# Hybrid attention and pooling transformer layer with squared-ReLU feed-forward and gate

A Trainium2 kernel in Tile, and a series of changes to it. Each change is traced through the code, then its result is given.

The kernel runs one layer over 1024 tokens of width 1024: layer norm, attention heads and window pooling, output projection, a squared-ReLU feed-forward and a gated embedding, with residual norms between them. Each operand of `mm3` is split into a high and a low F32R part, and `mm3` adds three matmuls per product into a PSUM bank. The feed-forward uses seven products `p1` to `p7` on quarter matrices instead of eight, so sums and differences of quarters are prepared on VectorE and GpSimd while ScalarE copies the high parts. SBUF and PSUM tiles share slots by tag (`ra`, `at`, `K`, `X`, `b0` to `b6`), and spilled values go through DRAM tiles. The framework derives every semaphore from tile accesses, and inside `tc.manual_schedule` the named engines keep the order of the code.

## The inputs

The reference program's inputs, by name, type and shape:

~~~text
x: float32 [1, 1024, 1024]
p: float32 [1, 1, 1024, 256]
emb_ln_g: float32 [1024]
emb_ln_b: float32 [1024]
w_in: float32 [1, 1024, 2048]
attn_out_g: float32 [1, 512]
w_pool: float32 [1, 4, 128, 128]
pool_scale: float32 [1, 512]
w_out: float32 [1, 1024, 1024]
ln1_g: float32 [1, 1024]
ln1_b: float32 [1, 1024]
w_up: float32 [1, 1024, 4096]
w_down: float32 [1, 4096, 1024]
ln2_g: float32 [1, 1024]
ln2_b: float32 [1, 1024]
w_ple: float32 [1, 256, 1024]
w_ple_gate: float32 [1, 1024, 1024]
ln3_g: float32 [1, 1024]
ln3_b: float32 [1, 1024]
~~~

## The kernel

This version passes the check below. Parts that the changes do not touch are left out, as marked.

~~~python
from contextlib import ExitStack
import concourse.bass as bass
import concourse.tile as tile
from concourse import mybir
from concourse.masks import make_identity
from concourse._compat import with_exitstack
F32 = mybir.dt.float32
F32R = mybir.dt.float32r
AF = mybir.ActivationFunctionType
ALU = mybir.AluOpType
AX = mybir.AxisListType
PSUM = bass.MemoryType.PSUM
DRAM = bass.MemoryType.DRAM
P = 128
S = 1024
D = 1024
NT = S // P
NK = D // P
CH = 512
NH = 8
HD = 64
FF = 4096
NF = FF // P
WINDOWS = (2, 4, 8, 16)
PAD = 16
ALPHA = float(2 ** 0.25)
LN_EPS = 1e-5
RMS_EPS = 1e-6
@with_exitstack
def hymba_layer(ctx: ExitStack, tc: tile.TileContext, x, p, emb_g, emb_b, w_in, attn_g, w_pool,
# ... lines 31 to 33 left out
    V, A, G, T = nc.vector, nc.scalar, nc.gpsimd, nc.tensor
# ... lines 35 to 37 left out
    const = ctx.enter_context(tc.tile_pool(name="const", bufs=1))
    small = ctx.enter_context(tc.tile_pool(name="small", bufs=4))
    sb = ctx.enter_context(tc.tile_pool(name="sb", bufs=1))
    pspool = ctx.enter_context(tc.tile_pool(name="ps", bufs=1, space=PSUM))
    dram = ctx.enter_context(tc.tile_pool(name="dram", bufs=1, space=DRAM))
    BUFS = {"X": 8, "K": 14, "ra": 6, "at": 4, "VS": 3, "DG": 1, "wr": 2, "wt": 4}
    def slot(tag, name, dt=F32):
        return sb.tile([P, 1024], dt, name=name, tag=tag, bufs=BUFS[tag])
    def big(name):
        return sb.tile([P, 2048], F32R, name=name, tag="X", bufs=BUFS["X"])
    def bank(tag, name="bk"):
        return pspool.tile([P, CH], F32, name=name, tag=tag, bufs=2)
    def split(src, h, l, eng=None):
        A.copy(out=h, in_=src)
        (eng or V).tensor_tensor(out=l, in0=src, in1=h.bitcast(F32), op=ALU.subtract)
    def mm3(ps, lh, ll, rh, rl, start, stop, **kw):
        T.matmul(ps, lhsT=lh, rhs=rh, start=start, stop=False, **kw)
        T.matmul(ps, lhsT=lh, rhs=rl, start=False, stop=False, **kw)
        T.matmul(ps, lhsT=ll, rhs=rh, start=False, stop=stop, **kw)
    def load(dst, src):
        nc.sync.dma_start(out=dst, in_=src)
    def load_split(src, h, l, shape=None, eng=None, raw=None):
        raw = slot("wr", "wraw") if raw is None else raw
        load(raw.rearrange(*shape[:1], **shape[1]) if shape else raw, src)
        split(raw, h, l, eng)
    def load_rows(tag, vec, name):
        t = slot(tag, name)
        load(t, vec.unsqueeze(0).broadcast_to([P, D]))
        return t
    def col_block(w, c0):
        h, l = slot("wt", "wh", F32R), slot("wt", "wl", F32R)
        sh = ("p (k c) -> p k c", dict(c=P))
        load_split(w[:, c0:c0 + P].rearrange("(k p) c -> p k c", p=P), h, l, sh)
        return h.rearrange(sh[0], **sh[1]), l.rearrange(sh[0], **sh[1])
    def norm_stats(src, tag="", st=None):
        if st is None:
            st = small.tile([P, 2, 6], F32, name="st", tag="st" + tag)
            for n in range(2):
                V.bn_stats(out=st[:, n, :], in_=src[:, n * CH:(n + 1) * CH])
        mv = small.tile([P, 2], F32, name="mv", tag="mv" + tag)
        V.bn_aggr(out=mv, in_=st)
        var = small.tile([P, 1], F32, name="var", tag="var" + tag)
        V.tensor_scalar_add(out=var, in0=mv[:, 1:2], scalar1=LN_EPS)
        rs = small.tile([P, 1], F32, name="rs", tag="rs" + tag)
        G.tensor_tensor(out=rs, in0=var, in1=mhalf[:, 0:1], op=ALU.pow)
        return mv, rs
    def norm_apply(src, dst, g, b, stats, done=None):
        mv, rs = stats
        parts = [slice(0, CH), slice(CH, D)] if done else [slice(0, D)]
        for cs in parts:
            V.scalar_tensor_tensor(out=dst[:, cs], in0=src[:, cs], scalar=mv[:, 0:1],
                                   in1=g[:, cs], op0=ALU.subtract, op1=ALU.mult)
        for cs in parts:
            V.scalar_tensor_tensor(out=dst[:, cs], in0=dst[:, cs], scalar=rs, in1=b[:, cs],
                                   op0=ALU.mult, op1=ALU.add)
            if done:
                done(cs)
    def layer_norm(src, dst, g, b, tag="", st=None, done=None):
        norm_apply(src, dst, g, b, norm_stats(src, tag, st), done)
    def transposed(src, tags, k0, n):
        tp = bank(tags, "tp")
        for j in range(n):
            T.transpose(tp[:, j * P:(j + 1) * P], src[:, (k0 + j) * P:(k0 + j + 1) * P], ident)
        return tp[:, 0:n * P].rearrange("p (k t) -> p k t", t=P)
    ident = const.tile([P, P], F32, name="ident")
    make_identity(nc, ident)
    mhalf = const.tile([P, 16], F32, name="mhalf")
    V.memset(mhalf, -0.5)
    rc = const.tile([P, 16], F32, name="rc")
    for i in range(16):
        V.memset(rc[:, i:i + 1], 1.0 / (i + 1))
    hm = const.tile([P, 2], F32, name="hm")
# ... lines 110 to 112 left out
    eps = const.tile([P, 1], F32, name="eps")
    V.memset(eps, RMS_EPS)
    osc = const.tile([P, NK], F32, name="osc")
    xspill = dram.tile([NT, P, D], F32, name="xspill")
    xh = [[big("xh").rearrange("p (k t) -> p k t", t=CH) for _ in range(2)] for _ in range(2)]
    xl = [[big("xl").rearrange("p (k t) -> p k t", t=CH) for _ in range(2)] for _ in range(2)]
    def x_ap(parts, k, c):
        return parts[c][k // 4][:, k % 4, :]
# ... lines 121 to 124 left out
    vspill = dram.tile([NT, P, D], F32, name="vspill")
    mspill = dram.tile([NK, P, S], F32, name="mspill")
    def fetch0(i):
        xt[i] = slot("K", "xt")
        load(xt[i], x[i * P:(i + 1) * P, :])
    def fetch_wv(kk):
        load_split(w_in[kk * 256:(kk + 1) * 256, 1024:1536]
                   .rearrange("(k p) c -> p k c", p=P), *wv[kk],
                   ("p (k c) -> p k c", dict(c=CH)), G if kk else V)
    def norm0(i):
        xn[i] = slot("K", "xn")
        layer_norm(xt[i], xn[i], g0, b0)
        ts = slice(i % 4 * P, (i % 4 + 1) * P)
        for q in range(2):
            tp = transposed(xn[i], "b4", 4 * q, 4)
            split(tp, xh[i // 4][q][:, :, ts], xl[i // 4][q][:, :, ts])
    def values(i):
        ts = slice(i % 4 * P, (i % 4 + 1) * P)
        pv = bank("b0", "pv")
        for k in range(NK):
            wh, wl = wv[k // 2]
            cs = slice(k % 2 * CH, (k % 2 + 1) * CH)
            mm3(pv, x_ap(xh, k, i // 4)[:, ts], x_ap(xl, k, i // 4)[:, ts], wh[:, cs], wl[:, cs],
                k == 0, k == NK - 1)
        vst = slot("ra", "vst", F32R)
        parts = vst.rearrange("p (h w d) -> p h w d", w=2, d=HD)
        split(pv.rearrange("p (h d) -> p h d", d=HD), parts[:, :, 0, :], parts[:, :, 1, :])
        load(vspill[i], vst.bitcast(F32))
    class Stream:
        def __init__(self):
            self.parts, self.names, self.due, self.rate = [], [], 0.0, 0.0
        def add(self, steps, name=None):
            self.parts.append(steps)
            self.names.append(name)
        def run(self, n):
            while n > 0 and self.parts:
                if next(self.parts[0], None) is None:
                    self.parts.pop(0)
                    self.names.pop(0)
                else:
                    n -= 1
        def share(self, amount):
            self.due += amount * self.rate
            self.run(int(self.due))
            self.due -= int(self.due)
        def until(self, name):
            while name in self.names:
                self.run(1)
        def finish(self):
            self.run(1 << 30)
# ... lines 175 to 181 left out
    def fetch(c0):
        if c0 not in loaded:
            loaded[c0] = col_block(w_in, c0)
    def proj_chunk(c0, c, evacuate):
        fetch(c0)
        wh, wl = loaded[c0]
        pq = bank("b0", "pq")
        for k in range(NK):
            mm3(pq, wh[:, k, :], wl[:, k, :], x_ap(xh, k, c), x_ap(xl, k, c),
                k == 0, k == NK - 1)
            if k == 1 and blocks.index(c0) + 1 < len(blocks):
                fetch(blocks[blocks.index(c0) + 1])
            if k == NK - 1:
                evacuate(slice(c * CH, (c + 1) * CH), pq)
            yield True
    def queries_keys(pr):
        t = {}
        def q_out(cs, pq):
            if "qs" not in t:
                t["qs"] = [slot("K", "qs", F32R) for _ in range(2)]
            for j in range(2):
                r, r2, qs = rows[j], rows[1 - j], t["qs"][j]
                A.copy(out=qs[r, cs], in_=pq[r])
                V.tensor_tensor(out=qs[r2, cs], in0=pq[r], in1=qs.bitcast(F32)[r, cs],
                                op=ALU.subtract)
# ... lines 207 to 222 left out
    def head_parts(t, j):
        return t["qs"][j], t["kh"][j], t["kl"][j]
    pspill = dram.tile([NT, P, D], F32, name="pspill")
# ... lines 226 to 249 left out
    def leave_embed(i):
        load(pspill[i], embedded[i])
# ... lines 252 to 254 left out
    def leave0(i):
        load(xspill[i], xn[i])
# ... lines 257 to 297 left out
    RATES = (0.37, 0.6)
    AHEAD = 3
    def head_values(pr, j):
        vs, h = slot("VS", "vs", F32R), 2 * pr + j
        load(vs.bitcast(F32).rearrange("p (t d) -> p t d", d=P),
             vspill[:, :, h * P:(h + 1) * P].rearrange("t p d -> p t d"))
        return vs.rearrange("p (t d) -> p t d", d=P)
    class Tile:
        def __init__(self, pr, j, t):
            self.pr, self.j, self.t, self.n = pr, j, t, (t + 1) * P
# ... lines 308 to 346 left out
    def gather(k):
# ... lines 348 to 354 left out
        ob = small.tile([HD, 2 * P], F32, name="ob", bufs=2)
# ... lines 356 to 360 left out
    def rms_square(pr):
        sq[pr] = slot("ra", "sq")
        A.activation(out=sq[pr], in_=oraw[pr], func=AF.Square)
    def rms_stats(pr):
        pm = bank("b6", "pm")[:, 0:2 * NT]
        for i in range(NT):
            T.matmul(pm[:, 2 * i:2 * i + 2], lhsT=sq[pr][:, i * P:(i + 1) * P], rhs=hm,
                     start=True, stop=True)
        rs = small.tile([P, 2 * NT], F32, name="rms", bufs=2)
        A.activation(out=rs, in_=pm, func=AF.Identity, bias=eps)
        G.tensor_tensor(out=rs, in0=rs, in1=mhalf, op=ALU.pow)
        ms[pr] = slot("K", "ms")
        G.tensor_copy(out=ms[pr].rearrange("p (n d) -> p n d", d=HD),
                      in_=rs.unsqueeze(2).broadcast_to([P, 2 * NT, HD]))
    def rms_apply(pr, c):
        cs = slice(c * CH, (c + 1) * CH)
        pb = bank("b6", "pb")
        for i in range(4):
            T.transpose(pb[:, i * P:(i + 1) * P],
                        ms[pr][:, (4 * c + i) * P:(4 * c + i + 1) * P], ident)
        V.scalar_tensor_tensor(out=oraw[pr][:, cs], in0=oraw[pr][:, cs],
                               scalar=osc[:, pr:pr + 1], in1=pb, op0=ALU.mult, op1=ALU.mult)
        if pr < 3 and c:
            load(mspill[pr], oraw[pr])
    pooled = {}
    def pool_steps(g):
        t = {}
        def u_out(cs, pq):
            if not t:
                t["h"], t["l"] = slot("K", "uh", F32R), slot("K", "ul", F32R)
            split(pq, t["h"][:, cs], t["l"][:, cs])
        return [proj_chunk(1536 + g * P, c, u_out) for c in range(2)] + [pool_group(g, t)]
    def pool_group(g, t):
        uh, ul = t["h"], t["l"]
        w = WINDOWS[g]
        wpr = small.tile([P, P], F32, name="wpr", bufs=1)
        load(wpr, w_pool[g])
        wph = small.tile([P, P], F32R, name="wph", bufs=1)
        wpl = small.tile([P, P], F32R, name="wpl", bufs=1)
# ... lines 400 to 416 left out
        e = small.tile([P, 16], F32, name="e", bufs=2)
# ... lines 418 to 462 left out
    NG = NF // 2
    korder = (7, 6, 5, 4, 0, 1, 2, 3)
    def mix(k):
        both = big("mix")
        mixh[k], mixl[k] = both[:, 0:S], both[:, S:2 * S]
        raw = pooled[0] if k == 4 else oraw[3] if k == 3 else None
        if raw is None:
            raw = slot("K", "mraw")
            load(raw, mspill[k])
        split(raw, mixh[k], mixl[k])
    OPS = {"p1": ("a11", "b11"), "p2": ("a12", "b21"), "p3": ("s4", "b22"), "p4": ("a22", "t4"),
           "p5": ("s1", "t1"), "p6": ("s2", "t2"), "p7": ("s3", "t3")}
    L, R = slice(0, CH), slice(CH, S)
    def tt(eng, o, i0, i1, op=ALU.subtract):
        eng.tensor_tensor(out=o, in0=i0, in1=i1, op=op)
    xb = {}
    def x_pair(name):
        xb[name] = [[slot("K", name + w, F32R).rearrange("p (k t) -> p k t", t=CH)
                     for _ in range(2)] for w in "hl"]
    def x_op(name, k):
        h, l = xb[name]
        if name[0] == "t":
            return h[:, k, :], l[:, k, :]
        return h[k // 2][:, k % 2, :], l[k // 2][:, k % 2, :]
    def x_split(name, tp, ts):
        h, l = xb[name]
        for m in range(2):
            split(tp[:, 2 * m:2 * m + 2, :], h[m][:, :, ts], l[m][:, :, ts])
    xval = {}
    tokens = "p (k t) -> p k t"
    def normed(i, tps):
        t = i % 4
        ts = slice(t * P, (t + 1) * P)
        xval[i] = slot("ra" if i < 6 else "K", "xval")
        if i < 4:
            for cs, name, tp in zip((L, R), ("b11", "b21"), tps):
                A.copy(out=xval[i][:, cs].rearrange(tokens, t=P), in_=tp)
                x_split(name, tp, ts)
            return
        x_sum("t1", t, tps)
        x_sum("t2", t, tps)
        if i < 6:
            x_split("b22", tps[1], ts)
    def x_sum(name, t, tps=None, eng=V):
        b11, b21, t1, t2 = [xval[i][:, cs] for i in (t, t + 4) for cs in (L, R)]
        v = lambda u: u.rearrange(tokens, t=P)
        if name == "t1":
            tt(V, v(t1), tps[0], v(b11))
        elif name == "t2":
            tt(V, v(t2), tps[1], v(t1))
        elif name == "t3":
            tt(eng, b11, t2, b11)
        else:
            tt(eng, b21, b21, t2)
    def x_part(name, t):
        if name not in xb:
            xb[name] = [big(name + w).rearrange(tokens, t=CH) for w in "hl"]
        b11, b21, t1, t2 = [xval[i][:, cs] for i in (t, t + 4) for cs in (L, R)]
        ts = slice(t * P, (t + 1) * P)
        val = {"t1": t1, "t2": t2, "t3": b11, "t4": b21}[name].rearrange(tokens, t=P)
        return val, xb[name][0][:, :, ts], xb[name][1][:, :, ts]
    def x_high(name, *ts):
        for t in ts:
            val, h, l = x_part(name, t)
            A.copy(out=h, in_=val)
    def x_low(name, *ts, eng=V):
        for t in ts:
            val, h, l = x_part(name, t)
            tt(eng, l, val, h.bitcast(F32))
    wraw, wop = {}, {}
    def up_load(g, f):
        wraw[g, f] = slot("DG" if f else "wr" if g else "VS", "uraw")
        load(wraw[g, f].rearrange("p (k c) -> p k c", c=P),
             w_up[:, (2 * g + f) * P:(2 * g + f + 1) * P].rearrange("(k p) c -> p k c", p=P))
    def up_high(g, names, val, tag):
        h, l = slot(tag, "uh", F32R), slot(tag, "ul", F32R)
        A.copy(out=h, in_=val)
        for name, cs in zip(names, (L, R)):
            wop[g, name] = h[:, cs], l[:, cs]
        return lambda eng=V: tt(eng, l, val, h.bitcast(F32))
    lows = {}
    def up_first_high(g, tag="at"):
        lows[g, 0] = up_high(g, ("a11", "a12"), wraw[g, 0], tag)
    def up_s21(g):
        r1, r2 = wraw[g, 0], wraw[g, 1]
        s21 = wraw[g, 2] = slot("VS" if g else "wr", "s21")
        tt(V, s21[:, R], r2[:, L], r2[:, R], ALU.add)
        tt(V, s21[:, L], s21[:, R], r1[:, L])
    def up_s21_high(g):
        lows[g, 1] = up_high(g, ("s2", "s1"), wraw[g, 2], "wt")
    def up_s3(g):
        tt(V, wraw[g, 1][:, L], wraw[g, 0][:, L], wraw[g, 1][:, L])
    def up_s3_high(g):
        lows[g, 2] = up_high(g, ("s3", "a22"), wraw[g, 1], "wt")
    def up_s4(g):
        tt(V, wraw[g, 0][:, R], wraw[g, 0][:, R], wraw[g, 2][:, L])
    def up_s4_high(g):
        both = slot("VS", "s4", F32R)
        wop[g, "s4"] = both[:, L], both[:, R]
        val = wraw[g, 0][:, R]
        A.copy(out=both[:, L], in_=val)
        lows[g, 3] = lambda: tt(V, both[:, R], val, both.bitcast(F32)[:, L])
    hspill = dram.tile([NG, P, 7 * CH], F32, name="hspill")
    tspill = dram.tile([NG, P, 4 * CH], F32, name="tspill")
    rspill = dram.tile([NT, P, D], F32, name="rspill")
    dsum = {}
    def down_fetch(g):
        dsum[g] = [slot("K", "draw") for _ in range(2)]
        for f in range(2):
            load(dsum[g][f], w_down[(2 * g + f) * P:(2 * g + f + 1) * P, :])
    def down_sums(g):
        r = dsum[g]
        tt(G, r[0][:, L], r[0][:, R], r[0][:, L])
        tt(G, r[0][:, R], r[1][:, R], r[0][:, R])
        tt(G, r[1][:, R], r[1][:, R], r[0][:, L])
        tt(G, r[1][:, L], r[1][:, L], r[1][:, R])
    def down_out(g):
        for n, (f, cs) in enumerate(((1, R), (0, L), (0, R), (1, L))):
            load(tspill[g, :, n * CH:(n + 1) * CH], dsum[g][f][:, cs])
    hid, ups = {}, {}
    def hidden(g, n):
        if (g, n) not in hid:
            hid[g, n] = slot("ra", "hid%d" % n)
        return hid[g, n]
    def square(o):
        A.activation(out=o, in_=o, func=AF.Square)
    def relu2(o, src=None):
        A.activation(out=o, in_=o if src is None else src, func=AF.Relu)
        square(o)
    def quarter(g, name):
        n, cs = {"a11": (0, L), "a12": (0, R), "s2": (1, L), "s1": (1, R), "s4": (2, L),
                 "s3": (2, R), "a22": (3, L), "a21": (3, R)}[name]
        return hidden(g, n)[:, cs]
    def up(g, name, cols=slice(0, CH)):
        a, b = OPS[name]
        wh, wl = wop[g, a]
        ab = "b4" if g % 2 == 0 else "b0"
        key = {"p5": "B", "p3": "B", "p2": "C"}.get(name, "A")
        first = name in ("p1", "p5", "p2")
        if first and cols.start == 0:
            ups[g, key] = bank("b2" if key == "B" else ab, "pu")
        for k in range(4):
            xh1, xl1 = x_op(b, k)
            ks = slice(k * P, (k + 1) * P)
            mm3(ups[g, key][:, cols], wh[:, ks], wl[:, ks], xh1[:, cols], xl1[:, cols],
                first and k == 0 and cols.start == 0, True,
                skip_group_check=not first or k > 0 or cols.start > 0)
    def keep(g, name):
        A.copy(out=quarter(g, name), in_=ups[g, "A"])
    def take(g, name, key):
        o = quarter(g, name)
        tt(V, o, ups[g, key], o, ALU.add)
    def hidden_sums(g, n):
        q = lambda name: quarter(g, name)
        if n == 0:
            tt(V, q("s1"), q("a21"), q("a22"), ALU.add)
            tt(V, q("s2"), q("s1"), q("a11"))
        else:
            tt(V, q("s4"), q("a12"), q("s2"))
            tt(V, q("s3"), q("a11"), q("a21"))
    def hidden_out(g, n):
        load(hspill[g, :, n * S:min(n * S + S, 7 * CH)],
             hidden(g, n)[:, L] if n == 3 else hidden(g, n))
# ... lines 626 to 628 left out
    x_pair("b21")
    xr = {}
    accs = ("b0", "b2", "b4")
    engines = {"V": V, "G": G}
    takes = ("VVVVVVVV", "GVGVGVGV", "GGVGGGVG")
    for i in range(3):
        xr[i] = slot("at", "xr")
        load(xr[i], xspill[i])
    for r0 in range(0, NT, 3):
        tiles = range(r0, min(NT, r0 + 3))
        acc = {(i, c): bank(accs[i - r0], "acc") for i in tiles for c in range(2)}
        if r0 == 3:
            x_pair("b22")
        final = r0 + 3 >= NT
        if final:
            up_load(0, 0)
            up_load(0, 1)
            up_first_high(0)
        wo = {}
        for n, k in enumerate(korder):
            wo[k] = slot("wt", "wh", F32R), slot("wt", "wl", F32R)
            raw = None
            if final and n > 5:
                raw = sb.tile([P, 2048], F32, name="wraw2", tag="X", bufs=BUFS["X"])[:, 0:D]
            load_split(w_out[k * P:(k + 1) * P, :], *wo[k], eng=engines[takes[r0 // 3][n]],
                       raw=raw)
            if r0 == 0:
                mix(k)
            if final and n == NK - 2:
                continue
            for i in tiles:
                for m in (n - 1, n) if final and n == NK - 1 else (n,):
                    km, ts = korder[m], slice(i * P, (i + 1) * P)
                    wh, wl = wo[km]
                    for c in range(2):
                        cs = slice(c * CH, (c + 1) * CH)
                        mm3(acc[i, c], mixh[km][:, ts], mixl[km][:, ts], wh[:, cs], wl[:, cs],
                            m == 0, m == NK - 1)
        if final:
            x_high("t2", 0, 1)
            x_low("t2", 0, 1)
            up_load(1, 0)
            break
        for i in tiles:
            for c in range(2):
                cs = slice(c * CH, (c + 1) * CH)
                V.scalar_tensor_tensor(out=xr[i][:, cs], in0=xr[i][:, cs], scalar=ALPHA,
                                       in1=acc[i, c], op0=ALU.mult, op1=ALU.add)
            layer_norm(xr[i], xr[i], g1, b1)
            tps = [transposed(xr[i], "b6", 4 * q, 4) for q in range(2)]
            normed(i, tps)
            load(rspill[i], xr[i])
            if i + 3 < NT:
                xr[i + 3] = slot("at", "xr")
                load(xr[i + 3], xspill[i + 3])
    NS = NG // 2
    stages = (("p1", "p2"), ("p6", "p5"), ("p3", "p7"), ("p4",))
    raws = (("at", "at"), ("K", "wr"), ("wt", "wt"), ("ra", "at"))
    draw, dop, dlow = {}, {}, {}
    def down_load(s, j, q):
        g = 2 * s + q
        for side in range(2):
            raw = draw[g, j, side] = slot(raws[j][q], "draw%d" % j)
            w1, w2 = [w_down[(2 * g + f) * P:(2 * g + f + 1) * P, :] for f in range(2)]
            if side == 0:
                load(raw[:, 0:CH if j == 3 else S], hspill[g, :, j * S:min(j * S + S, 7 * CH)])
            elif j == 1:
                load(raw, tspill[g, :, 0:2 * CH])
            else:
                t3, t4 = tspill[g, :, 2 * CH:3 * CH], tspill[g, :, 3 * CH:4 * CH]
                for cs, src in zip((L, R), ((w1[:, L], w2[:, L]), None, (w2[:, R], t3),
                                            (t4,))[j]):
                    load(raw[:, cs], src)
    def down_high(s, j, q):
        g = 2 * s + q
        for side in range(2):
            raw = draw[g, j, side]
            if j == 3:
                both = slot("K", "dop", F32R)
                h, l, raw = both[:, L], both[:, R], raw[:, L]
            elif j == 2:
                h, l = slot("K", "doph", F32R), slot("K", "dopl", F32R)
            else:
                both = big("dop")
                h, l = both[:, 0:S], both[:, S:2 * S]
            A.copy(out=h, in_=raw)
            if side:
                tt(G, l, raw, h.bitcast(F32))
            else:
                dlow[g, j] = l, raw, h.bitcast(F32)
            for name, cs in zip(stages[j], (L, R)):
                dop[g, OPS[name][side]] = h[:, cs], l[:, cs]
    def down_low(s, j, q):
        tt(V, *dlow[2 * s + q, j])
    xtags = ["DG", "VS", "VS", "VS", "ra", "ra", "ra", "ra"]
    xres = {}
    def fetch_rows(i):
        xres[i] = slot(xtags[i], f"xres{i}")
        load(xres[i], rspill[i])
    ET = mybir.EngineType
    ALL = {ET.PE, ET.DVE, ET.Activation, ET.Pool, ET.SP}
    started = set()
    def into(r, t, c, src):
        i, cs = 4 * r + t, slice(c * CH, (c + 1) * CH)
        if (i, c) in started:
            V.tensor_tensor(out=xres[i][:, cs], in0=xres[i][:, cs], in1=src, op=ALU.add)
        else:
            started.add((i, c))
            V.scalar_tensor_tensor(out=xres[i][:, cs], in0=xres[i][:, cs], scalar=ALPHA,
                                   in1=src, op0=ALU.mult, op1=ALU.add)
    takers = {"p1": (0, 0), "p6": (0, 1), "p7": (1, 1), "p4": (1, 0), "p5": (1, 1), "p3": (0, 1),
              "p2": (0, 0)}
    sums = {}
    def down(s, name, t):
        a, b = OPS[name]
        ts = slice(t * P, (t + 1) * P)
        first = name in ("p1", "p5", "p2")
        key = "A" if name in ("p1", "p6", "p7", "p4") else "C" if name == "p2" else "B"
        if first:
            sums[t, key] = bank("b0" if key == "C" or key == "B" and t > 1 else
                                "b6" if key == "B" else "b2" if t < 2 else "b4", "pd")
        ps = sums[t, key]
        for q in range(2):
            (ah, al), (bh, bl) = dop[2 * s + q, a], dop[2 * s + q, b]
            mm3(ps, ah[:, ts], al[:, ts], bh, bl, first and q == 0, True,
                skip_group_check=not first or q > 0)
        r, c = takers[name]
        into(r, t, c, ps)
    SEQ = [("p1", t) for t in range(4)]
    SEQ += [(name, t) for t in range(4) for name in ("p2", "p6")]
    SEQ += [(name, t) for name in ("p5", "p3", "p7", "p4") for t in range(4)]
    PLAN = {0: [("h", 0, 2, 0)], 1: [("d", 1, 1, 0)], 2: [("l", 0, 2, 0), ("d", 1, 0, 0)],
            3: [("h", 0, 2, 1), ("d", 1, 1, 1)], 5: [("l", 0, 2, 1)], 7: [("h", 0, 3, 0)],
# ... lines 762 to 765 left out
            26: [("l", 1, 1, 1)]}
    acts = {"h": down_high, "l": down_low, "d": down_load}
    FIRST = {6: [("h", 0, 2, 0)], 8: [("l", 0, 2, 0), ("h", 0, 2, 1)], 10: [("l", 0, 2, 1)],
             12: [("h", 0, 3, 0), ("d", 1, 0, 0)], 13: [("l", 0, 3, 0)],
# ... lines 770 to 774 left out
    def beside(s, n):
        plan = (PLAN if s else FIRST).get(n, ())
        for what, nx, j, q in plan:
            if s + nx < NS:
                acts[what](s + nx, j, q)
    with tc.manual_schedule(engines=ALL):
        stats, tps = {}, {}
        def finish_rows(i):
            for c in range(2):
                cs = slice(c * CH, (c + 1) * CH)
                V.scalar_tensor_tensor(out=xr[i][:, cs], in0=xr[i][:, cs], scalar=ALPHA,
                                       in1=acc[i, c], op0=ALU.mult, op1=ALU.add)
            stats[i] = norm_stats(xr[i])
        def b22_parts(i, w):
            ts = slice(i % 4 * P, (i % 4 + 1) * P)
            h, l = xb["b22"]
            for m in range(2):
                src, hm_ = tps[i][1][:, 2 * m:2 * m + 2, :], h[m][:, :, ts]
                if w == 0:
                    A.copy(out=hm_, in_=src)
                else:
                    tt(V, l[m][:, :, ts], src, hm_.bitcast(F32))
        H0, H1 = slice(0, CH // 2), slice(CH // 2, CH)
        up_s21(0)
        lows[0, 0]()
        x_sum("t3", 0, eng=G)
        x_sum("t4", 0, eng=G)
        up_first_high(1, "wt")
        x_high("t1", 0, 1)
        x_high("t3", 0)
        x_high("t4", 0)
        up_s21_high(0)
        finish_rows(6)
        x_low("t3", 0, eng=G)
        x_low("t4", 0, eng=G)
        up(0, "p1")
        lows[1, 0]()
        x_low("t1", 0)
        finish_rows(7)
        lows[0, 1]()
        x_low("t1", 1, eng=G)
        keep(0, "a11")
        up(0, "p2")
        norm_apply(xr[6], xr[6], g1, b1, stats[6])
        up(1, "p1")
        keep(1, "a11")
        take(0, "a11", "C")
        norm_apply(xr[7], xr[7], g1, b1, stats[7])
        up(1, "p2")
        x_sum("t3", 1, eng=G)
        x_sum("t4", 1, eng=G)
        up(0, "p6", H0)
        tps[6] = [transposed(xr[6], "b6", 4 * q, 4) for q in range(2)]
        normed(6, tps[6])
        x_high("t2", 2)
        b22_parts(6, 0)
        up(0, "p5", H0)
        tps[7] = [transposed(xr[7], tag, 4 * q, 4) for q, tag in enumerate(("b2", "b4"))]
        normed(7, tps[7])
        x_high("t2", 3)
        x_low("t2", 2)
        b22_parts(7, 0)
        x_low("t2", 3)
        for t in (2, 3):
            x_sum("t4", t, eng=G)
        x_high("t1", 2, 3)
        b22_parts(7, 1)
        up_s3(0)
        x_low("t1", 2, 3)
        up(0, "p6", H1)
        keep(0, "a21")
        up_s3_high(0)
        x_high("t3", 1)
        x_low("t3", 1, eng=G)
        for t in (2, 3):
            x_sum("t3", t)
        lows[0, 2]()
        x_high("t3", 2, 3)
        x_high("t4", 2, 3)
        x_low("t3", 2, 3)
        x_high("t4", 1)
        up(0, "p5", H1)
        x_low("t4", 1, 2, 3, eng=G)
        take(1, "a11", "C")
        up_s4(0)
        relu2(quarter(0, "a11"))
        b22_parts(6, 1)
        up_s4_high(0)
        lows[0, 3]()
        relu2(quarter(1, "a11"))
        down_fetch(0)
        for i in (6, 7):
            load(rspill[i], xr[i])
        for g in range(NG):
            n1, n2 = g + 1 if g + 1 < NG else None, g + 2 if g + 2 < NG else None
            m = g if g < 4 else g + 1
            if g:
                up(g, "p6")
                keep(g, "a21")
                relu2(quarter(g - 1, "a21"))
                up_s4_high(g)
                lows[g, 2]()
                if n1:
                    lows[n1, 0]()
            if n1:
                up_load(n1, 1)
                down_sums(m)
            else:
                for i in range(3):
                    fetch_rows(i)
                down_load(0, 1, 0)
            if g:
                up(g, "p5")
                lows[g, 3]()
                hidden_sums(g - 1, 0)
                hidden_out(g - 1, 1)
            if n2:
                up_load(n2, 0)
            if not n1:
                down_high(0, 0, 0)
                down_load(0, 1, 1)
            up(g, "p7")
            keep(g, "a22")
            take(g, "a22", "B")
            if g:
                hidden_sums(g - 1, 1)
                hidden_out(g - 1, 2)
            if m < NG:
                down_out(m)
            if m + 1 < NG:
                down_fetch(m + 1)
            if not n1:
                down_low(0, 0, 0)
                relu2(quarter(g, "a22"))
                down_high(0, 0, 1)
            if n1:
                if g:
                    up(n1, "p1")
                    keep(n1, "a11")
                relu2(quarter(g, "a22"))
                up_s21(n1)
                if g:
                    up(n1, "p2")
                    take(n1, "a11", "C")
                up_s21_high(n1)
                if not n2:
                    for q in range(2):
                        down_load(0, 0, q)
            up(g, "p4")
            relu2(quarter(g, "a12"), ups[g, "A"])
            hidden_out(g, 0)
            hidden_out(g, 3)
            if g == 3:
                down_sums(4)
            if n1:
                if g:
                    relu2(quarter(n1, "a11"))
                lows[n1, 1]()
                up_s3(n1)
            else:
                down_low(0, 0, 1)
                down_high(0, 1, 0)
            up(g, "p3")
            take(g, "a21", "B")
            if n1:
# ... lines 940 to 943 left out
            else:
                down_low(0, 1, 0)
                down_high(0, 1, 1)
                fetch_rows(3)
                down_load(0, 2, 0)
            if g == 3:
                down_out(4)
                down_fetch(5)
        for s in range(NS - 1):
            for n, (name, t) in enumerate(SEQ):
                down(s, name, t)
                if s == 0:
                    g = NG - 1
                    if n == 0:
                        relu2(quarter(g, "a21"))
                        down_low(0, 1, 1)
                        down_load(0, 2, 1)
                    if n in (1, 2):
                        hidden_sums(g, n - 1)
                        hidden_out(g, n)
                    if n == 2:
                        for i in range(4, NT):
                            fetch_rows(i)
                    if n == 3:
                        down_load(0, 3, 0)
                        down_load(0, 3, 1)
                beside(s, n)
    gw, graw = [], []
    tags = iter(["at"] * 4 + ["wt"] * 4)
    g2 = load_rows("K", ln2_g[0], "g2")
    b2 = load_rows("K", ln2_b[0], "b2")
    def gate_rest(k):
        h, l = gw[k]
        G.tensor_tensor(out=l, in0=graw[k], in1=h.bitcast(F32), op=ALU.subtract)
    def gate_weights(k):
        if k < 4:
            gw.append((slot(next(tags), "gwh", F32R), slot(next(tags), "gwl", F32R)))
        else:
            both = big("gw")
            gw.append((both[:, 0:D], both[:, D:2 * D]))
        graw.append(slot("ra" if k % 4 < 2 else "wr", "graw"))
        load(graw[k], w_gate[k * P:(k + 1) * P, :])
        A.copy(out=gw[k][0], in_=graw[k])
    for k in range(4):
        gate_weights(k)
        gate_rest(k)
    x2 = {}
    lneps = const.tile([P, 1], F32, name="lneps")
    V.memset(lneps, LN_EPS)
    unused = []
    def act_stats(i, tag):
        s1, nm, s2, var, rs = [small.tile([P, 1], F32, name=nme, tag=nme + tag)
                               for nme in ("s1", "nm", "s2", "va", "ra")]
        A.activation(out=unused[0], in_=xres[i], func=AF.Identity, accum_out=s1)
        A.activation(out=nm, in_=s1, func=AF.Identity, scale=-1.0 / D)
        A.activation(out=unused[0], in_=xres[i], func=AF.Square, bias=nm, accum_out=s2)
        A.activation(out=var, in_=s2, func=AF.Identity, scale=1.0 / D, bias=lneps)
        G.tensor_tensor(out=rs, in0=var, in1=mhalf[:, 0:1], op=ALU.pow)
        return nm, rs
    def act_apply(i, stats, g, b, step, cs=slice(0, D)):
        nm, rs = stats
        if step == 0:
            V.scalar_tensor_tensor(out=xres[i][:, cs], in0=xres[i][:, cs], scalar=nm,
                                   in1=g[:, cs], op0=ALU.add, op1=ALU.mult)
        else:
            V.scalar_tensor_tensor(out=xres[i][:, cs], in0=xres[i][:, cs], scalar=rs,
                                   in1=b[:, cs], op0=ALU.mult, op1=ALU.add)
    def turn2(i):
        both = big("x2")
        x2[i] = [both[:, w * S:(w + 1) * S].rearrange("p (k t) -> p k t", t=P) for w in range(2)]
        tps = [transposed(xres[i], "b0", 4 * q, 4) for q in range(2)]
        for q, tp in enumerate(tps):
            A.copy(out=x2[i][0][:, 4 * q:4 * q + 4, :], in_=tp)
        return tps
    def rest2(i, tps, qs=(0, 1)):
        for q in qs:
            tp = tps[q]
            ks = slice(4 * q, 4 * q + 4)
            V.tensor_tensor(out=x2[i][1][:, ks, :], in0=tp, in1=x2[i][0].bitcast(F32)[:, ks, :],
                            op=ALU.subtract)
    halves = (slice(0, CH), slice(CH, D))
    def gate(i, sg, pe, cs, c, eng):
        (xh2, xl2) = x2[i]
        pg = bank("b6" if c % 2 else "b4", "pg")[:, 0:cs.stop - cs.start]
        for k in range(NK):
            mm3(pg, xh2[:, k, :], xl2[:, k, :], gw[k][0][:, cs], gw[k][1][:, cs],
                k == 0, k == NK - 1)
        A.activation(out=sg[:, cs], in_=pg, func=AF.Sigmoid)
        eng.tensor_tensor(out=sg[:, cs], in0=sg[:, cs], in1=pe[:, cs], op=ALU.mult)
    def merge(i, sg, cs):
        V.scalar_tensor_tensor(out=xres[i][:, cs], in0=xres[i][:, cs], scalar=ALPHA,
                               in1=sg[:, cs], op0=ALU.mult, op1=ALU.add)
    def store(i, cs):
        load(out[i * P:(i + 1) * P, cs], xres[i][:, cs])
    quarters = [slice(c, c + 256) for c in range(0, D, 256)]
    with tc.manual_schedule(engines={mybir.EngineType.PE, mybir.EngineType.DVE}):
        for n, (name, t) in enumerate(SEQ[:12]):
            down(NS - 1, name, t)
            beside(NS - 1, n)
        unused.append(big("unused").bitcast(F32)[:, 0:D])
        for k in range(4, NK):
            gate_weights(k)
        g3 = load_rows("K", ln3_g[0], "g3")
        b3 = load_rows("K", ln3_b[0], "b3")
        rest = [("p5", 0), ("p5", 1), ("p3", 0), ("p5", 2), ("p3", 1), ("p5", 3), ("p3", 2),
                ("p3", 3)] + SEQ[20:]
        st2, tps = {}, {}
        def after(n):
            if n in (2, 4):
                st2[n // 2 - 1] = act_stats(n // 2 - 1, "2")
                gate_rest(5 + n // 2)
            if 4 <= n < 12:
                i, m = (n - 4) // 4, (n - 4) % 4
                act_apply(i, st2[i], g2, b2, m // 2, halves[m % 2])
            if n == 9:
                tps[0] = turn2(0)
            if n in (12, 13):
                rest2(0, tps[0], (n - 12,))
        with tc.manual_schedule(engines={mybir.EngineType.Pool}):
            gate_rest(4)
            gate_rest(5)
            for n, (name, t) in enumerate(rest[:8]):
                down(NS - 1, name, t)
                after(n)
        for n, (name, t) in enumerate(rest[8:], 8):
            down(NS - 1, name, t)
            after(n)
        st2[2] = act_stats(2, "2")
        st3 = {}
        for i in range(NT):
            last = i == NT - 1
            sg, pe = slot("K", "sg"), slot("K", "pe")
            load(pe, pspill[i])
            if not last:
                gate(i, sg, pe, halves[0], 0, G)
                tps[i + 1] = turn2(i + 1)
                if i + 2 < NT:
                    for step in range(2):
                        act_apply(i + 2, st2[i + 2], g2, b2, step)
                if i + 3 < NT:
                    st2[i + 3] = act_stats(i + 3, "2")
                gate(i, sg, pe, halves[1], 1, G)
                rest2(i + 1, tps[i + 1])
            if i:
                for step in range(2):
                    act_apply(i - 1, st3[i - 1], g3, b3, step)
                store(i - 1, slice(0, D))
            if not last:
                for cs in halves:
                    merge(i, sg, cs)
                st3[i] = act_stats(i, "3")
        st = small.tile([P, 4, 6], F32, name="st", tag="st4")
        for c, cs in enumerate(quarters):
            gate(i, sg, pe, cs, c, V)
            merge(i, sg, cs)
            V.bn_stats(out=st[:, c, :], in_=xres[i][:, cs])
        layer_norm(xres[i], xres[i], g3, b3, st=st, done=lambda cs: store(i, cs))
_INS = ['x', 'p', 'emb_ln_g', 'emb_ln_b', 'w_in', 'attn_out_g', 'w_pool', 'pool_scale', 'w_out',
        'ln1_g', 'ln1_b', 'w_up', 'w_down', 'ln2_g', 'ln2_b', 'w_ple', 'w_ple_gate',
        'ln3_g', 'ln3_b']
_OUTS = [((1, 1024, 1024), 'float32')]
def kernel(**inputs):
    import numpy as _np
# ... lines 1107 to 1112 left out
    for name in _INS:
        a = _np.ascontiguousarray(inputs[name])
        arrays[f"in_{name}_dram"] = a
        args.append(nc.dram_tensor(f"in_{name}_dram", a.shape, _mybir.dt.from_np(a.dtype), kind="ExternalInput").ap())
    for i, (shape, dtype) in enumerate(_OUTS):
        dt = _mybir.dt.from_np(_np.dtype(dtype))
        args.append(nc.dram_tensor(f"out_{i}_dram", shape, dt, kind="ExternalOutput").ap())
    with _tile.TileContext(nc, schedule_with_timeline_sim=True) as tc:
        hymba_layer(tc, *args)
    r = _run(nc, [arrays], core_ids=[0])
    got = tuple(r.results[0][f"out_{i}_dram"] for i in range(len(_OUTS)))
    return got[0]
~~~

## The check

Each version is built for the chip and then run in the instruction-level simulator with its race detector on. The run must end, and the outputs must be finite and agree with the reference within bounds. A version can fail by a data race (a PSUM bank conflict among them), a semaphore race, a deadlock, NaN or inf, wrong values, a read of memory that it has not written, or a refusal by the build. The simulator fills memory that was never written with NaN and refuses most reads of bytes that still belong to an earlier tile. Tile gives a tile its slot at its first write; tiles of one tag take their slots in the order in which the code first writes them, while other ready work may be reordered; a deadlock over slots is found when the kernel is built.

## Change 1, to the kernel above

~~~diff
--- before.py
+++ after.py
@@ -835,6 +835,7 @@
         x_low("t2", 2)
         b22_parts(7, 0)
         x_low("t2", 3)
+        up(0, "p5", H0)
         for t in (2, 3):
             x_sum("t4", t, eng=G)
         x_high("t1", 2, 3)
@@ -988,26 +989,8 @@
         gate_weights(k)
         gate_rest(k)
     x2 = {}
-    lneps = const.tile([P, 1], F32, name="lneps")
-    V.memset(lneps, LN_EPS)
-    unused = []
-    def act_stats(i, tag):
-        s1, nm, s2, var, rs = [small.tile([P, 1], F32, name=nme, tag=nme + tag)
-                               for nme in ("s1", "nm", "s2", "va", "ra")]
-        A.activation(out=unused[0], in_=xres[i], func=AF.Identity, accum_out=s1)
-        A.activation(out=nm, in_=s1, func=AF.Identity, scale=-1.0 / D)
-        A.activation(out=unused[0], in_=xres[i], func=AF.Square, bias=nm, accum_out=s2)
-        A.activation(out=var, in_=s2, func=AF.Identity, scale=1.0 / D, bias=lneps)
-        G.tensor_tensor(out=rs, in0=var, in1=mhalf[:, 0:1], op=ALU.pow)
-        return nm, rs
-    def act_apply(i, stats, g, b, step, cs=slice(0, D)):
-        nm, rs = stats
-        if step == 0:
-            V.scalar_tensor_tensor(out=xres[i][:, cs], in0=xres[i][:, cs], scalar=nm,
-                                   in1=g[:, cs], op0=ALU.add, op1=ALU.mult)
-        else:
-            V.scalar_tensor_tensor(out=xres[i][:, cs], in0=xres[i][:, cs], scalar=rs,
-                                   in1=b[:, cs], op0=ALU.mult, op1=ALU.add)
+    def norm2(i):
+        layer_norm(xres[i], xres[i], g2, b2, "2")
     def turn2(i):
         both = big("x2")
         x2[i] = [both[:, w * S:(w + 1) * S].rearrange("p (k t) -> p k t", t=P) for w in range(2)]
@@ -1015,13 +998,11 @@
         for q, tp in enumerate(tps):
             A.copy(out=x2[i][0][:, 4 * q:4 * q + 4, :], in_=tp)
         return tps
-    def rest2(i, tps, qs=(0, 1)):
-        for q in qs:
-            tp = tps[q]
+    def rest2(i, tps):
+        for q, tp in enumerate(tps):
             ks = slice(4 * q, 4 * q + 4)
             V.tensor_tensor(out=x2[i][1][:, ks, :], in0=tp, in1=x2[i][0].bitcast(F32)[:, ks, :],
                             op=ALU.subtract)
-    halves = (slice(0, CH), slice(CH, D))
     def gate(i, sg, pe, cs, c, eng):
         (xh2, xl2) = x2[i]
         pg = bank("b6" if c % 2 else "b4", "pg")[:, 0:cs.stop - cs.start]
@@ -1035,63 +1016,50 @@
                                in1=sg[:, cs], op0=ALU.mult, op1=ALU.add)
     def store(i, cs):
         load(out[i * P:(i + 1) * P, cs], xres[i][:, cs])
+    halves = (slice(0, CH), slice(CH, D))
     quarters = [slice(c, c + 256) for c in range(0, D, 256)]
     with tc.manual_schedule(engines={mybir.EngineType.PE, mybir.EngineType.DVE}):
         for n, (name, t) in enumerate(SEQ[:12]):
             down(NS - 1, name, t)
             beside(NS - 1, n)
-        unused.append(big("unused").bitcast(F32)[:, 0:D])
         for k in range(4, NK):
             gate_weights(k)
         g3 = load_rows("K", ln3_g[0], "g3")
         b3 = load_rows("K", ln3_b[0], "b3")
-        rest = [("p5", 0), ("p5", 1), ("p3", 0), ("p5", 2), ("p3", 1), ("p5", 3), ("p3", 2),
-                ("p3", 3)] + SEQ[20:]
-        st2, tps = {}, {}
-        def after(n):
-            if n in (2, 4):
-                st2[n // 2 - 1] = act_stats(n // 2 - 1, "2")
-                gate_rest(5 + n // 2)
-            if 4 <= n < 12:
-                i, m = (n - 4) // 4, (n - 4) % 4
-                act_apply(i, st2[i], g2, b2, m // 2, halves[m % 2])
-            if n == 9:
-                tps[0] = turn2(0)
-            if n in (12, 13):
-                rest2(0, tps[0], (n - 12,))
         with tc.manual_schedule(engines={mybir.EngineType.Pool}):
             gate_rest(4)
             gate_rest(5)
-            for n, (name, t) in enumerate(rest[:8]):
+            for name, t in SEQ[12:17]:
                 down(NS - 1, name, t)
-                after(n)
-        for n, (name, t) in enumerate(rest[8:], 8):
+            norm2(0)
+            gate_rest(6)
+            for name, t in SEQ[17:24]:
+                down(NS - 1, name, t)
+            gate_rest(7)
+            tps = turn2(0)
+            rest2(0, tps)
+            for name, t in SEQ[24:26]:
+                down(NS - 1, name, t)
+            norm2(1)
+        for name, t in SEQ[26:]:
             down(NS - 1, name, t)
-            after(n)
-        st2[2] = act_stats(2, "2")
-        st3 = {}
         for i in range(NT):
             last = i == NT - 1
             sg, pe = slot("K", "sg"), slot("K", "pe")
             load(pe, pspill[i])
             if not last:
                 gate(i, sg, pe, halves[0], 0, G)
-                tps[i + 1] = turn2(i + 1)
-                if i + 2 < NT:
-                    for step in range(2):
-                        act_apply(i + 2, st2[i + 2], g2, b2, step)
-                if i + 3 < NT:
-                    st2[i + 3] = act_stats(i + 3, "2")
+                tps = turn2(i + 1)
                 gate(i, sg, pe, halves[1], 1, G)
-                rest2(i + 1, tps[i + 1])
             if i:
-                for step in range(2):
-                    act_apply(i - 1, st3[i - 1], g3, b3, step)
+                layer_norm(xres[i - 1], xres[i - 1], g3, b3)
                 store(i - 1, slice(0, D))
             if not last:
+                rest2(i + 1, tps)
+                if i + 2 < NT:
+                    norm2(i + 2)
                 for cs in halves:
                     merge(i, sg, cs)
-                st3[i] = act_stats(i, "3")
         st = small.tile([P, 4, 6], F32, name="st", tag="st4")
         for c, cs in enumerate(quarters):
             gate(i, sg, pe, cs, c, V)
~~~

The change adds a second `up(0, "p5", H0)`, replaces `act_stats`/`act_apply` with `layer_norm` through a new `norm2`, and reorders the closing `SEQ` steps around it. Two things are to be checked: whether the `b2` bank left in `ups[0, "B"]` holds each `p5` product exactly once when `take` and `p3` use it, and whether every `xres[i]` has received all its `down` sums before `norm2(i)` reads it.

`up` takes a new bank when `first and cols.start == 0`, so the second `up(0, "p5", H0)` binds `ups[0, "B"]` to a fresh `b2` tile, and the first call's bank has no reader. Tag `b2` has two slots. `finish_rows(7)` empties both `acc` banks, the first `pu` and `tps[7][0]` follow, and the first `pu` is released once its own 12 matmuls end. In the new bank `start` is set once, at `k == 0` of `H0`. The Trainium skill's page "PSUM — Partial Sum Buffer" says this clears the written bits of the whole bank, so `H1` overwrites on first touch and then adds. `p3` adds to complete sums.

By `takers`, `into` adds to `xres[0]` to `xres[3]` only in the steps `p1`, `p2`, `p6` and `p3`. `norm2(0)` follows `SEQ[12:17]`, which ends with `("p3", 0)`. `norm2(1)` follows `SEQ[24:26]`, past `("p3", 1)` at index 17. `norm2(2)` and later ones stand after `SEQ[26:]`. `into` and the norm's statistics run on DVE in code order, so each norm reads finished rows.

Verdict: it passes the check.

Result: the version passed the check.

## Change 2, on top of change 1

~~~diff
--- before.py
+++ after.py
@@ -644,6 +644,7 @@
             up_load(0, 0)
             up_load(0, 1)
             up_first_high(0)
+            lows[0, 0]()
         wo = {}
         for n, k in enumerate(korder):
             wo[k] = slot("wt", "wh", F32R), slot("wt", "wl", F32R)
@@ -796,23 +797,15 @@
                     tt(V, l[m][:, :, ts], src, hm_.bitcast(F32))
         H0, H1 = slice(0, CH // 2), slice(CH // 2, CH)
         up_s21(0)
-        lows[0, 0]()
-        x_sum("t3", 0, eng=G)
-        x_sum("t4", 0, eng=G)
+        x_high("t1", 0, 1)
         up_first_high(1, "wt")
-        x_high("t1", 0, 1)
-        x_high("t3", 0)
-        x_high("t4", 0)
+        x_low("t1", 0, 1, eng=G)
+        finish_rows(6)
         up_s21_high(0)
-        finish_rows(6)
-        x_low("t3", 0, eng=G)
-        x_low("t4", 0, eng=G)
         up(0, "p1")
-        lows[1, 0]()
-        x_low("t1", 0)
+        lows[0, 1]()
+        lows[1, 0](G)
         finish_rows(7)
-        lows[0, 1]()
-        x_low("t1", 1, eng=G)
         keep(0, "a11")
         up(0, "p2")
         norm_apply(xr[6], xr[6], g1, b1, stats[6])
@@ -821,14 +814,15 @@
         take(0, "a11", "C")
         norm_apply(xr[7], xr[7], g1, b1, stats[7])
         up(1, "p2")
-        x_sum("t3", 1, eng=G)
-        x_sum("t4", 1, eng=G)
+        for t in (0, 1):
+            x_sum("t3", t, eng=G)
+        for t in (0, 1):
+            x_sum("t4", t, eng=G)
+        tps[6] = [transposed(xr[6], "b6", 4 * q, 4) for q in range(2)]
         up(0, "p6", H0)
-        tps[6] = [transposed(xr[6], "b6", 4 * q, 4) for q in range(2)]
         normed(6, tps[6])
         x_high("t2", 2)
         b22_parts(6, 0)
-        up(0, "p5", H0)
         tps[7] = [transposed(xr[7], tag, 4 * q, 4) for q, tag in enumerate(("b2", "b4"))]
         normed(7, tps[7])
         x_high("t2", 3)
@@ -845,17 +839,17 @@
         up(0, "p6", H1)
         keep(0, "a21")
         up_s3_high(0)
-        x_high("t3", 1)
-        x_low("t3", 1, eng=G)
+        x_high("t3", 0, 1)
+        x_low("t3", 0, 1, eng=G)
         for t in (2, 3):
             x_sum("t3", t)
         lows[0, 2]()
         x_high("t3", 2, 3)
         x_high("t4", 2, 3)
         x_low("t3", 2, 3)
-        x_high("t4", 1)
+        x_high("t4", 0, 1)
         up(0, "p5", H1)
-        x_low("t4", 1, 2, 3, eng=G)
+        x_low("t4", 0, 1, 2, 3, eng=G)
         take(1, "a11", "C")
         up_s4(0)
         relu2(quarter(0, "a11"))
~~~

The change moves `lows[0, 0]()` ahead of the `wo` loop, drops the earlier `up(0, "p5", H0)`, and reorders the `t1`, `t3`, `t4` splits and `tps[6]`. Two things are to be checked: whether `ups[0, "B"]` gets a `b2` bank and both column halves before `p3` accumulates, and whether each engine's new order lets every operand part be written before its reader without a circular wait.

The remaining `up(0, "p5", H0)` stands after `x_low("t2", 3)`, takes a `b2` bank and sets `start` at `k == 0`. `up(0, "p5", H1)` continues in that bank, and `up(g, "p3")` comes later, in trip `g == 0`. This order is sound.

Tag `ra` has six slots, filled by `xval[0]` to `xval[5]`. Pool's `x_sum` calls for `t` in `(0, 1)` are the last reads of `xval[4]` and `xval[5]`. The two freed slots go to the `hid0` tiles of `keep(0, "a11")` and `keep(1, "a11")`, which are read again in the loop over `g`.

`keep(0, "a21")` then needs a slot for `hid3`, while two `hid0` and `xval[0]` to `xval[3]` hold all six. Those four hold, or are still to receive, the `t3` and `t4` values that `x_high("t3", 0, 1)`, `x_high("t3", 2, 3)`, `x_high("t4", 2, 3)` and `x_high("t4", 0, 1)` must read. All are ScalarE copies behind `keep(0, "a21")` in the fixed order. The copy waits for a slot, the slot for a split, the split for the copy. `up_s3_high(0)` is stuck too, so `wraw[0, 1]` keeps the only `DG` slot from `up_load(1, 1)`.

Verdict: it deadlocks.

Result: the version deadlocked.

~~~text
DeadlockException: Deadlock detected!
Tile hid3_4790 (needed by I-4791, InstTensorCopy from kernel.py::611) is waiting for a slot of tag 'ra' of pool 'sb' (bufs=6); all of that tag's slots are held by hid0_4658, hid0_4688, xval_4049, xval_4086, xval_4123, xval_4362.
Tile uraw_4847 (needed by I-4848, InstDMACopy from kernel.py::58) is waiting for a slot of tag 'DG' of pool 'sb' (bufs=1); all of that tag's slots are held by uraw_4446.
If the tiles on a line above must be live at the same time, raise bufs= for their tag or give some of them another tag.
  line 1082, in kernel: with _tile.TileContext(nc, schedule_with_timeline_sim=True) as tc:
~~~

## Change 3, on top of change 1

~~~diff
--- before.py
+++ after.py
@@ -605,8 +605,7 @@
             xh1, xl1 = x_op(b, k)
             ks = slice(k * P, (k + 1) * P)
             mm3(ups[g, key][:, cols], wh[:, ks], wl[:, ks], xh1[:, cols], xl1[:, cols],
-                first and k == 0 and cols.start == 0, True,
-                skip_group_check=not first or k > 0 or cols.start > 0)
+                first and k == 0, True, skip_group_check=not first or k > 0)
     def keep(g, name):
         A.copy(out=quarter(g, name), in_=ups[g, "A"])
     def take(g, name, key):
@@ -644,6 +643,7 @@
             up_load(0, 0)
             up_load(0, 1)
             up_first_high(0)
+            lows[0, 0]()
         wo = {}
         for n, k in enumerate(korder):
             wo[k] = slot("wt", "wh", F32R), slot("wt", "wl", F32R)
@@ -796,23 +796,15 @@
                     tt(V, l[m][:, :, ts], src, hm_.bitcast(F32))
         H0, H1 = slice(0, CH // 2), slice(CH // 2, CH)
         up_s21(0)
-        lows[0, 0]()
-        x_sum("t3", 0, eng=G)
-        x_sum("t4", 0, eng=G)
+        x_high("t1", 0, 1)
         up_first_high(1, "wt")
-        x_high("t1", 0, 1)
-        x_high("t3", 0)
-        x_high("t4", 0)
+        x_low("t1", 0, 1, eng=G)
+        finish_rows(6)
         up_s21_high(0)
-        finish_rows(6)
-        x_low("t3", 0, eng=G)
-        x_low("t4", 0, eng=G)
         up(0, "p1")
-        lows[1, 0]()
-        x_low("t1", 0)
+        lows[0, 1]()
+        lows[1, 0](G)
         finish_rows(7)
-        lows[0, 1]()
-        x_low("t1", 1, eng=G)
         keep(0, "a11")
         up(0, "p2")
         norm_apply(xr[6], xr[6], g1, b1, stats[6])
@@ -821,14 +813,15 @@
         take(0, "a11", "C")
         norm_apply(xr[7], xr[7], g1, b1, stats[7])
         up(1, "p2")
-        x_sum("t3", 1, eng=G)
-        x_sum("t4", 1, eng=G)
+        for t in (0, 1):
+            x_sum("t3", t, eng=G)
+        for t in (0, 1):
+            x_sum("t4", t, eng=G)
+        tps[6] = [transposed(xr[6], "b6", 4 * q, 4) for q in range(2)]
         up(0, "p6", H0)
-        tps[6] = [transposed(xr[6], "b6", 4 * q, 4) for q in range(2)]
         normed(6, tps[6])
         x_high("t2", 2)
         b22_parts(6, 0)
-        up(0, "p5", H0)
         tps[7] = [transposed(xr[7], tag, 4 * q, 4) for q, tag in enumerate(("b2", "b4"))]
         normed(7, tps[7])
         x_high("t2", 3)
@@ -845,17 +838,17 @@
         up(0, "p6", H1)
         keep(0, "a21")
         up_s3_high(0)
-        x_high("t3", 1)
-        x_low("t3", 1, eng=G)
+        x_high("t3", 0, 1)
+        x_low("t3", 0, 1, eng=G)
         for t in (2, 3):
             x_sum("t3", t)
         lows[0, 2]()
         x_high("t3", 2, 3)
         x_high("t4", 2, 3)
         x_low("t3", 2, 3)
-        x_high("t4", 1)
+        x_high("t4", 0, 1)
         up(0, "p5", H1)
-        x_low("t4", 1, 2, 3, eng=G)
+        x_low("t4", 0, 1, 2, 3, eng=G)
         take(1, "a11", "C")
         up_s4(0)
         relu2(quarter(0, "a11"))
~~~

The change makes `up` pass `start` on the first `k` of `H1` as well as `H0`, and reorders the operand splits, `tps[6]` and `lows[0, 0]()`. Two things are to be checked: whether `p3` adds to the `p5` sums in all columns of `ups[0, "B"]`, and whether the `t1`, `t3` and `t4` parts of all four token tiles are written before the matmuls that read them.

With `first and k == 0`, `up(0, "p5", H0)` and `up(0, "p5", H1)` both set `start` in one `b2` bank. The Trainium skill's page "PSUM — Partial Sum Buffer" states that such a matmul clears the written bits of the whole 2 KiB bank. After `H1`, columns 0 to 255 have clear bits, so `p3` overwrites their `p5` sums and `take(0, "a21", "B")` would add `p3` alone there. That fault shows only in values, once a build runs.

The build stops earlier, at the splits. The six `ra` slots start with `xval[0]` to `xval[5]`. Pool's `x_sum` calls for `t` in `(0, 1)` release `xval[4]` and `xval[5]`, and `keep(0, "a11")` and `keep(1, "a11")` take both slots for long-lived `hid0` tiles. `keep(0, "a21")` needs a slot for `hid3`, but `xval[0]` to `xval[3]` hold the other four until every `x_high` of `t3` and `t4` has read them. Those ScalarE copies, from `x_high("t3", 0, 1)` to `x_high("t4", 0, 1)`, stand behind `keep(0, "a21")` in the manual order. Copy, slot and split wait on each other. `up_s3_high(0)` is also behind, so `wraw[0, 1]` never leaves the one `DG` slot.

Verdict: it deadlocks.

Result: the version deadlocked.

~~~text
DeadlockException: Deadlock detected!
Tile hid3_4790 (needed by I-4791, InstTensorCopy from kernel.py::610) is waiting for a slot of tag 'ra' of pool 'sb' (bufs=6); all of that tag's slots are held by hid0_4658, hid0_4688, xval_4049, xval_4086, xval_4123, xval_4362.
Tile uraw_4847 (needed by I-4848, InstDMACopy from kernel.py::58) is waiting for a slot of tag 'DG' of pool 'sb' (bufs=1); all of that tag's slots are held by uraw_4446.
If the tiles on a line above must be live at the same time, raise bufs= for their tag or give some of them another tag.
  line 1081, in kernel: with _tile.TileContext(nc, schedule_with_timeline_sim=True) as tc:
~~~

## Change 4, on top of change 1

~~~diff
--- before.py
+++ after.py
@@ -835,7 +835,6 @@
         x_low("t2", 2)
         b22_parts(7, 0)
         x_low("t2", 3)
-        up(0, "p5", H0)
         for t in (2, 3):
             x_sum("t4", t, eng=G)
         x_high("t1", 2, 3)
@@ -998,8 +997,9 @@
         for q, tp in enumerate(tps):
             A.copy(out=x2[i][0][:, 4 * q:4 * q + 4, :], in_=tp)
         return tps
-    def rest2(i, tps):
-        for q, tp in enumerate(tps):
+    def rest2(i, tps, qs=(0, 1)):
+        for q in qs:
+            tp = tps[q]
             ks = slice(4 * q, 4 * q + 4)
             V.tensor_tensor(out=x2[i][1][:, ks, :], in0=tp, in1=x2[i][0].bitcast(F32)[:, ks, :],
                             op=ALU.subtract)
~~~

The change removes the later of two `up(0, "p5", H0)` calls and gives `rest2` a `qs` argument defaulting to both halves. Two things are to be checked: whether the remaining call fills the `H0` columns of `ups[0, "B"]` from complete `s1` and `t1` parts, and whether each `rest2` call writes both halves of `x2[i][1]` before `gate(i, ...)` reads them.

The remaining `up(0, "p5", H0)` follows `b22_parts(6, 0)`. Its weights are `wop[0, "s1"]`, whose high part `up_s21_high(0)` writes and whose low part `lows[0, 1]()` writes. `H0` is columns 0 to 255, token tiles 0 and 1, written by `x_high("t1", 0, 1)`, `x_low("t1", 0)` and `x_low("t1", 1, eng=G)`. All these lines are traced earlier, so PE is made to wait for each writer. The call takes a `b2` bank, sets `start` only at `k == 0`, and sums 4 values of `k` with 3 matmuls each. `H1` lands on clear bits, so it overwrites first and then adds; every column holds `p5` once before `p3`.

Both callers, `rest2(0, tps)` and `rest2(i + 1, tps)`, omit `qs`, so `q` is 0 and 1. The slices `ks` cover 0 to 3 and 4 to 7, which are all eight `xl2[:, k, :]` that `gate` reads. `rest2(0, tps)` precedes the loop, and trip `i` runs `rest2(i + 1, tps)` before trip `i + 1` calls `gate`. Trip 6 supplies tile 7, so every low part is written before it is read.

Verdict: it passes the check.

Result: the version passed the check.

## Change 5, on top of change 1

~~~diff
--- before.py
+++ after.py
@@ -644,6 +644,7 @@
             up_load(0, 0)
             up_load(0, 1)
             up_first_high(0)
+            lows[0, 0]()
         wo = {}
         for n, k in enumerate(korder):
             wo[k] = slot("wt", "wh", F32R), slot("wt", "wl", F32R)
@@ -835,7 +836,6 @@
         x_low("t2", 2)
         b22_parts(7, 0)
         x_low("t2", 3)
-        up(0, "p5", H0)
         for t in (2, 3):
             x_sum("t4", t, eng=G)
         x_high("t1", 2, 3)
~~~

The change calls `lows[0, 0]()` right after `up_first_high(0)`, keeping the later call, and removes the second `up(0, "p5", H0)`. Two things are to be checked: whether both calls write the same low parts from an unmodified `wraw[0, 0]` into an `at` slot that is free, and whether the remaining `p5` call over `H0` opens the bank that `H1` and `p3` continue.

`up_first_high(0)` stores in `lows[0, 0]` a call that writes `l` as `val` minus `h`, with `val` all of `wraw[0, 0]`. Between the two calls `up_s21(0)` only reads that tile, as `r1`; its first later writer is `up_s4(0)`, after `up(0, "p1")` and `up(0, "p2")`. Both DVE writes thus store the same values, and both precede the PE readers. Tag `at` has four slots: `xr[6]`, `xr[7]`, `h` and `l` fill them. `xr[5]` is released after `load(rspill[5], xr[5])` in the round before, which waits for nothing in the final round, and no printed line between the calls claims another `at` slot.

The remaining `up(0, "p5", H0)` has `cols.start == 0`, so it takes a `b2` bank, freed from `acc` by `finish_rows(7)`, and sets `start` at `k == 0`. This clears the whole bank's written bits. `up(0, "p5", H1)` takes no new bank and sets no `start`: its first matmul per column overwrites and the rest add. `tps[7][0]` uses the other `b2` slot. `p3` finds one full `p5` in all 512 columns.

Verdict: it passes the check.

Result: the version passed the check.

## Change 6, on top of change 1

~~~diff
--- before.py
+++ after.py
@@ -835,7 +835,6 @@
         x_low("t2", 2)
         b22_parts(7, 0)
         x_low("t2", 3)
-        up(0, "p5", H0)
         for t in (2, 3):
             x_sum("t4", t, eng=G)
         x_high("t1", 2, 3)
@@ -879,13 +878,12 @@
                     lows[n1, 0]()
             if n1:
                 up_load(n1, 1)
-                down_sums(m)
+                down_sums(g)
             else:
                 for i in range(3):
                     fetch_rows(i)
-                down_load(0, 1, 0)
+            up(g, "p5")
             if g:
-                up(g, "p5")
                 lows[g, 3]()
                 hidden_sums(g - 1, 0)
                 hidden_out(g - 1, 1)
@@ -894,6 +892,7 @@
             if not n1:
                 down_high(0, 0, 0)
                 down_load(0, 1, 1)
+                down_load(0, 1, 0)
             up(g, "p7")
             keep(g, "a22")
             take(g, "a22", "B")
~~~

The change passes `g` instead of `m` to `down_sums`, runs `up(g, "p5")` for `g == 0` too, removes the repeated `H0` call, and moves `down_load(0, 1, 0)` later. Two things are to be checked: whether every `dsum` pair is summed exactly once before its `down_out`, and whether `ups[0, "B"]` holds each `p5` product exactly once when `take` and `p3` use it.

In trips 0 to 3 `g` equals `m`, and trip 3 also runs `down_sums(4)` before `down_out(4)`, so pairs 0 to 4 are stored as sums. From trip 4 on `m` is `g + 1`. There `down_sums(4)` sums pair 4 again, after its store, while `down_out(5)` stores `dsum[5]`, which has only been loaded. `down_sums(5)` comes in trip 5, and the tracked write-after-read makes it wait until the store has read the raw bytes. The lag repeats through trip 14: `tspill[5]` to `tspill[15]`, eleven of sixteen pairs, hold plain quarters of `w_down`, and pair 15 is never summed.

`up(0, "p5")` over all columns takes a fresh `b2` bank and sets `start` at its first matmul. `ups[0, "B"]` then names that bank, with each `p5` product once; the earlier halves lie in one bank with no reader.

`down_load` fetches `tspill` as the `t1` to `t4` operands of `p5`, `p6`, `p7` and `p4`. For pairs 5 to 15 those products multiply raw quarters instead of differences, and `into` adds them to `xres`, so the output is finite and wrong.

Verdict: it gives wrong values.

Result: the version gave wrong values.

~~~text
output 0 (1, 1024, 1024): relative error 9.098e-01 (under 2e-2 is asked for); farthest at (0, 999, 971): -15.63724136352539 for 29.743967056274414
~~~
